# A change to a kernel

A Trainium2 kernel in Tile. Each change is traced through the code before it is run; then its result is given, and at the end why.

## The inputs

From the reference program:

~~~python
D_MODEL = 1024
BATCH = 1
SEQ = 1024
DEPTH = 1
N_HEADS = 16
HEAD_DIM = D_MODEL // N_HEADS
D_ATTN = N_HEADS * HEAD_DIM
BLOCK_Q = 128
SB_SCALE = HEAD_DIM ** -0.5
POOL_WINDOWS = (2, 4, 8, 16)
N_POOL_GROUPS = len(POOL_WINDOWS)
D_POOL = D_MODEL
POOL_GROUP_DIM = D_POOL // N_POOL_GROUPS
SPLITS = (D_ATTN, D_ATTN, D_ATTN, D_ATTN, D_POOL, D_POOL, D_MODEL, D_MODEL)
IN_COLS = sum(SPLITS)
EPS = 1e-6
kernel_name = "hybrid_stickbreak_pool_block"
_drawn_inputs = setup_inputs
def setup_inputs(seed: int = 0) -> dict:
    key = jax.random.key(seed)
    ks = jax.random.split(key, 13)
    f32 = jnp.float32
    nrm = lambda k, shape, s: jax.random.normal(k, shape, f32) * s
    return {
        "x": nrm(ks[0], (BATCH, SEQ, D_MODEL), 1.0),
        "c": nrm(ks[1], (BATCH, D_MODEL), 1.0),
        "norm_gain": 1.0 + nrm(ks[2], (DEPTH, D_MODEL), 0.05),
        "w_ada": nrm(ks[3], (DEPTH, D_MODEL, 3 * D_MODEL), 0.5 * D_MODEL ** -0.5),
        "b_ada": nrm(ks[4], (DEPTH, 3 * D_MODEL), 0.01),
        "w_in": nrm(ks[5], (DEPTH, D_MODEL, IN_COLS), D_MODEL ** -0.5),
        "pool_w": nrm(ks[6], (DEPTH, N_POOL_GROUPS, POOL_GROUP_DIM, POOL_GROUP_DIM), POOL_GROUP_DIM ** -0.5),
        "pool_scale": 1.0 + nrm(ks[7], (DEPTH, D_POOL), 0.1),
        "w_branch_a": nrm(ks[8], (DEPTH, D_ATTN, D_MODEL), D_ATTN ** -0.5),
        "w_branch_b": nrm(ks[9], (DEPTH, D_POOL, D_MODEL), D_POOL ** -0.5),
        "w_out": nrm(ks[10], (DEPTH, D_MODEL, D_MODEL), D_MODEL ** -0.5),
        "final_gain": 1.0 + nrm(ks[11], (D_MODEL,), 0.05),
    }
def setup_inputs(seed=0):
    import zlib
    import numpy as np
    out = dict(_drawn_inputs(seed))
    spreads = {}
    factors = {'norm_gain': 5.294, 'b_ada': 8.0, 'pool_scale': 5.329}
    for name, (base, spread) in spreads.items():
        noise = np.random.default_rng([zlib.crc32(name.encode()), seed]).standard_normal(out[name].shape)
        drawn = base * np.exp(spread * noise) if base else spread * noise
        out[name] = __import__('jax').numpy.asarray(drawn.astype(out[name].dtype))
    for name, factor in factors.items():
        out[name] = (out[name] * factor).astype(out[name].dtype)
    return out
~~~

## The kernel

This version passes the check below.

~~~python
from contextlib import ExitStack
import concourse.bass as bass
import concourse.tile as tile
from concourse import mybir
from concourse._compat import with_exitstack
from concourse.masks import make_identity
F32 = mybir.dt.float32
F32R = mybir.dt.float32r
AF = mybir.ActivationFunctionType
ALU = mybir.AluOpType
PSUM = bass.MemoryType.PSUM
P = 128
D = 1024
S = 1024
KB = D // P
NP = 8
HD = 64
EPS = 1e-6
WINDOWS = (2, 4, 8, 16)
CQ, CK, CV, CZA, CU, CZB, CMA, CMB = (8 * i for i in range(8))
@with_exitstack
def block_kernel(ctx, tc, a, out):
    nc = tc.nc
    v, act, gp = nc.vector, nc.scalar, nc.gpsimd
    def pool(name, **kw):
        return tc.tile_pool(name=name, bufs=1, reuse_waits="tile", **kw)
    const = ctx.enter_context(pool("const"))
    big = ctx.enter_context(pool("big"))
    wts = ctx.enter_context(pool("wts"))
    dram = ctx.enter_context(tc.tile_pool(name="dram", bufs=1, space=bass.MemoryType.DRAM))
    psp = ctx.enter_context(tc.tile_pool(name="psp", bufs=2, space=PSUM))
    def bank(tag, name):
        return psp.tile([P, 512], F32, tag=tag, name=name)
    ga_d = dram.tile([NP, P, S], F32, name="ga_d")
    sa_d = dram.tile([KB, P, S], F32, name="sa_d")
    mb_d = dram.tile([KB, P, S], F32, name="mb_d")
    ident = const.tile([P, P], F32, name="ident")
    make_identity(nc, ident)
    ones = const.tile([P, P], F32, name="ones")
    gp.memset(ones, 1.0)
    mhalf = const.tile([P, 8], F32, name="mhalf")
    gp.memset(mhalf, -0.5)
    vecs = const.tile([P, 40], F32, name="vecs")
    nc.sync.dma_start(vecs, a["vecs"])
    c_v, gain_v, psc_v = vecs[:, 0:8], vecs[:, 8:16], vecs[:, 16:24]
    bada_v = vecs[:, 24:40]
    def split(src, shape, pl, tag, bufs, hi_eng, lo_eng, name):
        hl = pl.tile([shape[0], 2] + list(shape[1:]), F32R, tag=tag, bufs=bufs, name=name)
        hi, lo = hl[:, 0], hl[:, 1]
        copy_to(hi_eng, hi, src)
        lo_eng.tensor_tensor(lo, src, hi.bitcast(F32), op=ALU.subtract)
        return hi, lo
    def copy_to(eng, dst, src):
        if eng is act:
            act.copy(dst, src)
        elif eng is gp:
            gp.tensor_scalar(dst, src, 1.0, 0.0, op0=ALU.mult, op1=ALU.add)
        else:
            v.tensor_copy(dst, src)
    def load_w(src, name, hi_eng, lo_eng):
        raw = wts.tile([P, KB, P], F32, tag="raw", bufs=2, name=name + "_raw")
        nc.sync.dma_start(raw.rearrange("p k c -> p (k c)"), src)
        return split(raw, [P, KB, P], wts, "whl", 2, hi_eng, lo_eng, name)
    def mm3(ps, whl, mhl, kbs, mov, first=True, last=True):
        (wh, wl), (mh, ml) = whl, mhl
        n = len(kbs)
        for i, kb in enumerate(kbs):
            for j, (w, m) in enumerate(((wh, mh), (wh, ml), (wl, mh))):
                nc.tensor.matmul(
                    ps, w[:, kb], mov(m, kb),
                    start=first and i == 0 and j == 0, stop=last and i == n - 1 and j == 2,
                )
    hT = big.tile([P, 2, KB, S], F32R, tag="hm", bufs=1, name="hT")
    h_hi, h_lo = hT[:, 0], hT[:, 1]
    with pool("init") as init:
        sig = const.tile([P, 8], F32, name="csig")
        act.activation(sig, c_v, AF.Sigmoid)
        sc = const.tile([P, 8], F32, name="csilu")
        v.tensor_mul(sc, c_v, sig)
        xs = []
        ssq = const.tile([P, 8], F32, name="ssq")
        for sb in range(8):
            x_sb = init.tile([P, D], F32, tag="x", bufs=8, name=f"x{sb}")
            nc.sync.dma_start(x_sb, a["x"][sb * P:(sb + 1) * P, :])
            xs.append(x_sb)
        acc = init.tile([P, 2 * D], F32, name="acc")
        for kb in range(KB):
            wa = init.tile([P, 2 * D], F32, tag="wa", bufs=3, name=f"wa{kb}")
            nc.sync.dma_start(wa, a["w_ada"][kb * P:(kb + 1) * P, 0:2 * D])
            if kb == 0:
                v.tensor_scalar_mul(acc, wa, sc[:, 0:1])
            else:
                v.scalar_tensor_tensor(acc, wa, sc[:, kb:kb + 1], acc, ALU.mult, ALU.add)
        rstd = const.tile([P, 8], F32, name="rstd")
        for sb in range(8):
            junk = init.tile([P, D], F32, tag="junk", bufs=1, name=f"junk{sb}")
            act.activation(junk, xs[sb], AF.Square, accum_out=ssq[:, sb:sb + 1])
            ms = init.tile([P, 1], F32, tag="ms", bufs=2, name=f"ms{sb}")
            gp.tensor_scalar(ms, ssq[:, sb:sb + 1], 1.0 / D, EPS, op0=ALU.mult, op1=ALU.add)
            gp.tensor_tensor(rstd[:, sb:sb + 1], ms, mhalf[:, 0:1], op=ALU.pow)
            act.mul(xs[sb], xs[sb], rstd[:, sb:sb + 1])
        mps = bank("av", "mps")
        for j in range(16):
            nc.tensor.matmul(mps[:, j:j + 1], acc[:, j * P:(j + 1) * P], ones[:, 0:1], start=True, stop=True)
        mod = const.tile([P, 16], F32, name="mod")
        v.tensor_add(mod, mps[:, 0:16], bada_v)
        aff = const.tile([P, 8], F32, name="aff")
        v.scalar_tensor_tensor(aff, mod[:, 8:16], 1.0, gain_v, ALU.add, ALU.mult)
        for sh in range(2):
            for kb in range(KB):
                pt = bank("tr", f"xt{sh}_{kb}")
                for i in range(4):
                    nc.tensor.transpose(pt[:, i * P:(i + 1) * P], xs[4 * sh + i][:, kb * P:(kb + 1) * P], ident)
                hf = init.tile([P, 512], F32, tag="hf", bufs=3, name=f"hf{sh}_{kb}")
                act.activation(hf, pt, AF.Identity, bias=mod[:, kb:kb + 1], scale=aff[:, kb:kb + 1])
                sl = slice(sh * 512, sh * 512 + 512)
                v.tensor_copy(h_hi[:, kb, sl], hf)
                v.tensor_sub(h_lo[:, kb, sl], hf, h_hi[:, kb, sl].bitcast(F32))
    def hmov(sh):
        return lambda m, kb: m[:, kb, sh * 512:sh * 512 + 512]
    def project(ct, name, use, he, le):
        whl = load_w(a["w_in"][ct], name, he, le)
        for sh in range(2):
            ps = bank("pj", f"{name}_{sh}")
            mm3(ps, whl, (h_hi, h_lo), range(KB), hmov(sh))
            use(sh, ps)
    with pool("pb") as pb:
        invn = pb.tile([P, 16], F32, name="invn")
        for j in range(16):
            gp.memset(invn[:, j:j + 1], 1.0 / (16 - j))
        gb = pb.tile([P, 2, KB, S], F32R, name="gb")
        for g, win in enumerate(WINDOWS):
            dhl = []
            for cb in range(2):
                j = 2 * g + cb
                u = pb.tile([P, S + 16], F32, tag="u", bufs=2, name=f"u{j}")
                v.memset(u[:, S:], 0.0)
                project(CU + j, f"wu{j}", lambda sh, ps: act.copy(u[:, sh * 512:sh * 512 + 512], ps), v, gp)
                cur, n, step = u, S + 16, 1
                while step < win:
                    nxt = pb.tile([P, S + 16], F32, tag="win", bufs=2, name=f"win{j}_{step}")
                    n -= step
                    v.tensor_add(nxt[:, :n], cur[:, :n], cur[:, step:step + n])
                    cur, step = nxt, 2 * step
                t0 = S - win + 1
                d = pb.tile([P, S], F32, tag="win", bufs=2, name=f"d{j}")
                v.scalar_tensor_tensor(d[:, :t0], cur[:, :t0], 1.0 / win, u[:, :t0], ALU.mult, ALU.subtract)
                tl = pb.tile([P, 16], F32, tag="tl", bufs=2, name=f"tl{j}")
                v.tensor_mul(tl[:, :win - 1], cur[:, t0:S], invn[:, 16 - win + 1:])
                v.tensor_sub(d[:, t0:], tl[:, :win - 1], u[:, t0:S])
                dhl.append(split(d, [P, S], pb, "dhl", 3, v, v, f"dhl{j}"))
            praw = pb.tile([P, 2, 256], F32, tag="praw", bufs=1, name=f"praw{g}")
            nc.sync.dma_start(praw, a["pool_w"][g].rearrange("(k p) d -> p k d", p=P))
            ph, pl_ = split(praw, [P, 2, 256], pb, "phl", 1, v, v, f"phl{g}")
            for ob in range(2):
                j = 2 * g + ob
                zs = pb.tile([P, S], F32, tag="zs", bufs=2, name=f"zs{j}")
                def silu(sh, ps):
                    z = zs[:, sh * 512:sh * 512 + 512]
                    act.activation(z, ps, AF.Sigmoid)
                    v.tensor_mul(z, ps, z)
                project(CZB + j, f"wzb{j}", silu, v, gp)
                for sh in range(2):
                    sl = slice(sh * 512, sh * 512 + 512)
                    ps = bank("tr", f"pool{j}_{sh}")
                    for cb in range(2):
                        (dh, dl) = dhl[cb]
                        oc = slice(ob * P, ob * P + P)
                        for i, (w, m) in enumerate(((ph, dh), (ph, dl), (pl_, dh))):
                            nc.tensor.matmul(ps, w[:, cb, oc], m[:, sl], start=cb == 0 and i == 0, stop=cb == 1 and i == 2)
                    z = zs[:, sl]
                    v.scalar_tensor_tensor(z, ps, psc_v[:, j:j + 1], z, ALU.mult, ALU.mult)
                    act.copy(gb[:, 0, j, sl], z)
                    v.tensor_sub(gb[:, 1, j, sl], z, gb[:, 0, j, sl].bitcast(F32))
        for j in range(KB):
            sm = pb.tile([P, S], F32, tag="zs", bufs=2, name=f"sm{j}")
            project(CMB + j, f"wmb{j}", lambda sh, ps: act.activation(sm[:, sh * 512:sh * 512 + 512], ps, AF.Sigmoid), v, gp)
            whl = load_w(a["w_branch_b"][j], f"wb{j}", v, gp)
            for sh in range(2):
                ps = bank("pj", f"pb{j}_{sh}")
                mm3(ps, whl, (gb[:, 0], gb[:, 1]), range(KB), hmov(sh))
                s = sm[:, sh * 512:sh * 512 + 512]
                v.tensor_mul(s, ps, s)
            nc.sync.dma_start(mb_d[j], sm)
    with pool("at") as at:
        def project_pair(p):
            qs, kh, kl = [], None, None
            qs = [at.tile([P, S], F32R, tag=f"q{h}", bufs=2, name=f"q{p}_{h}") for h in range(2)]
            kh = at.tile([P, 2, S], F32R, tag="kh", bufs=2, name=f"kh{p}")
            kl = at.tile([P, S], F32R, tag="kl", bufs=2, name=f"kl{p}")
            vv = at.tile([P, 8, 2, 2, HD], F32R, tag="vv", bufs=2, name=f"vv{p}")
            za = at.tile([P, S], F32, tag="za", bufs=2, name=f"za{p}")
            def use_q(sh, ps):
                sl = slice(sh * 512, sh * 512 + 512)
                for h in range(2):
                    r, o = slice(64 * h, 64 * h + 64), slice(64 - 64 * h, 128 - 64 * h)
                    act.copy(qs[h][r, sl], ps[r])
                    v.tensor_sub(qs[h][o, sl], ps[r], qs[h][r, sl].bitcast(F32))
            def use_k(sh, ps):
                sl = slice(sh * 512, sh * 512 + 512)
                for h in range(2):
                    r, o = slice(64 * h, 64 * h + 64), slice(64 - 64 * h, 128 - 64 * h)
                    act.copy(kh[r, h, sl], ps[r])
                    v.tensor_sub(kl[r, sl], ps[r], kh[r, h, sl].bitcast(F32))
                    nc.sync.dma_start(kh[o, h, sl].bitcast(F32), kh[r, h, sl].bitcast(F32))
            def use_v(sh, ps):
                vt = at.tile([P, 512], F32, tag="vt", bufs=2, name=f"vt{p}_{sh}")
                act.copy(vt, ps)
                pt = bank("tr", f"vtr{p}_{sh}")
                for i in range(4):
                    nc.tensor.transpose(pt[:, i * P:(i + 1) * P], vt[:, i * P:(i + 1) * P], ident)
                src = pt.rearrange("p (b h d) -> p b h d", b=4, h=2)
                hi, lo = (vv[:, 4 * sh:4 * sh + 4, :, i, :] for i in range(2))
                act.copy(hi, src)
                v.tensor_sub(lo, src, hi.bitcast(F32))
            def use_za(sh, ps):
                z = za[:, sh * 512:sh * 512 + 512]
                act.activation(z, ps, AF.Sigmoid)
                v.tensor_mul(z, ps, z)
            project(CQ + p, f"wq{p}", use_q, v, gp)
            project(CK + p, f"wk{p}", use_k, v, gp)
            project(CV + p, f"wv{p}", use_v, v, gp)
            project(CZA + p, f"wza{p}", use_za, v, gp)
            return qs, kh, kl, vv, za
        def project_ma(j):
            sa = at.tile([P, S], F32, tag="sa", bufs=1, name=f"sa{j}")
            project(CMA + j, f"wma{j}", lambda sh, ps: act.activation(sa[:, sh * 512:sh * 512 + 512], ps, AF.Sigmoid), v, gp)
            nc.sync.dma_start(sa_d[j], sa)
        def attend(p, st):
            qs, kh, kl, vv, za = st
            for h in range(2):
                r = slice(64 * h, 64 * h + 64)
                for t in range(4):
                    rows = []
                    for qb in (2 * t, 2 * t + 1):
                        n0 = qb * P
                        W = S - n0
                        om = at.tile([P, S], F32, tag="om", bufs=3, name=f"om{p}_{h}_{qb}")
                        be = at.tile([P, S], F32, tag="be", bufs=4, name=f"be{p}_{h}_{qb}")
                        nch = (W + 511) // 512
                        b0 = 0
                        for i in range(nch):
                            n = -(-((W - b0) // P) // (nch - i)) * P
                            zp = bank("z", f"z{p}_{h}_{qb}_{i}")
                            ks = slice(n0 + b0, n0 + b0 + n)
                            qsl = slice(n0, n0 + P)
                            nc.tensor.matmul(zp[:, :n], qs[h][:, qsl], kh[:, h, ks], start=True, stop=False)
                            nc.tensor.matmul(zp[:, :n], qs[h][r, qsl], kl[r, ks], start=False, stop=True)
                            act.activation(om[:, b0:b0 + n], zp[:, :n], AF.Sigmoid, scale=-0.125)
                            act.activation(be[:, b0:b0 + n], zp[:, :n], AF.Sigmoid, scale=0.125)
                            b0 += n
                        for tl, fill in ((om, 1.0), (be, 0.0)):
                            gp.affine_select(out=tl[:, :P], in_=tl[:, :P], pattern=[[1, P]], compare_op=ALU.is_gt, fill=fill, base=0, channel_multiplier=-1)
                        v.tensor_tensor_scan(om[:, :W], om[:, :W], om[:, :W], 1.0, ALU.mult, ALU.min)
                        v.tensor_mul(be[:, 1:W], be[:, 1:W], om[:, :W - 1])
                        rows.append(be)
                    av = bank("av", f"av{p}_{h}_{t}")[:, :256]
                    k0 = 2 * t
                    steps = []
                    for kp in range(t, 4):
                        pt = bank("tr", f"wt{p}_{h}_{t}_{kp}")
                        blocks = []
                        off = 0
                        for kb in (2 * kp, 2 * kp + 1):
                            qn = min(2, kb - k0 + 1)
                            for i in range(qn):
                                col = (kb - k0 - i) * P
                                nc.tensor.transpose(pt[:, off + i * P:off + (i + 1) * P], rows[i][:, col:col + P], ident)
                            blocks.append((kb, off, qn * P))
                            off += qn * P
                        wt = at.tile([P, 2, 512], F32R, tag="wt", bufs=3, name=f"wt{p}_{h}_{t}_{kp}")
                        act.copy(wt[:, 0, :off], pt[:, :off])
                        v.tensor_sub(wt[:, 1, :off], pt[:, :off], wt[:, 0, :off].bitcast(F32))
                        if kp == t:
                            blocks.reverse()
                        for kb, o, n in blocks:
                            for i in range(2):
                                steps.append((vv[:, kb, h], wt[:, i, o:o + n], n))
                    for i, (st_, mv, n) in enumerate(steps):
                        nc.tensor.matmul(av[:, :n], st_.rearrange("p a d -> p (a d)"), mv, start=i == 0, stop=i == len(steps) - 1)
                    sl = slice(t * 256, t * 256 + 256)
                    tp = at.tile([P, 256], F32, tag="tp", bufs=2, name=f"tp{p}_{h}_{t}")
                    act.copy(tp[r], av[64:128])
                    v.tensor_add(tp[r], av[0:64], tp[r])
                    v.tensor_mul(za[r, sl], tp[r], za[r, sl])
            nc.sync.dma_start(ga_d[p], za)
        st = project_pair(0)
        for p in range(NP):
            attend(p, st)
            if p + 1 < NP:
                st = project_pair(p + 1)
            project_ma(p)
    with pool("fin") as fin:
        gacc = fin.tile([P, D], F32, name="gacc")
        for kb in range(KB):
            wg = fin.tile([P, D], F32, tag="ld", bufs=2, name=f"wg{kb}")
            nc.sync.dma_start(wg, a["w_ada"][kb * P:(kb + 1) * P, 2 * D:])
            if kb == 0:
                v.tensor_scalar_mul(gacc, wg, sc[:, 0:1])
            else:
                v.scalar_tensor_tensor(gacc, wg, sc[:, kb:kb + 1], gacc, ALU.mult, ALU.add)
        bg = fin.tile([P, D], F32, name="bg")
        nc.sync.dma_start(bg, a["b_gate"].broadcast_to([P, D]))
        fg = fin.tile([P, D], F32, name="fg")
        nc.sync.dma_start(fg, a["final_gain"].broadcast_to([P, D]))
        for hf in range(2):
            sl = slice(hf * 512, hf * 512 + 512)
            ps = bank("av", f"gate{hf}")
            nc.tensor.matmul(ps, ones, gacc[:, sl], start=True, stop=True)
            v.tensor_add(bg[:, sl], ps, bg[:, sl])
        m_all = big.tile([P, 2, KB, S], F32R, tag="hm", bufs=1, name="m_all")
        for sh in range(2):
            sl = slice(sh * 512, sh * 512 + 512)
            ga = []
            for p in range(NP):
                g_ = fin.tile([P, 512], F32, tag="graw", bufs=3, name=f"graw{sh}_{p}")
                nc.sync.dma_start(g_, ga_d[p][:, sl])
                ga.append(split(g_, [P, 512], fin, "k4", 14, act, gp, f"ga{sh}_{p}"))
            for j in range(KB):
                whl = load_w(a["w_branch_a"][j], f"wa{sh}_{j}", act, gp)
                s_ = fin.tile([P, 512], F32, tag="s_", bufs=2, name=f"s{sh}_{j}")
                nc.sync.dma_start(s_, sa_d[j][:, sl])
                m_ = fin.tile([P, 512], F32, tag="m_", bufs=2, name=f"m{sh}_{j}")
                nc.sync.dma_start(m_, mb_d[j][:, sl])
                ps = bank("pj", f"pa{sh}_{j}")
                n = 0
                for p in range(NP):
                    for w, m in ((whl[0], ga[p][0]), (whl[0], ga[p][1]), (whl[1], ga[p][0])):
                        nc.tensor.matmul(ps, w[:, p], m, start=n == 0, stop=n == 23)
                        n += 1
                v.tensor_mul(s_, ps, s_)
                v.tensor_add(m_, m_, s_)
                act.copy(m_all[:, 0, j, sl], m_)
                v.tensor_sub(m_all[:, 1, j, sl], m_, m_all[:, 0, j, sl].bitcast(F32))
        ys = {}
        for sh in range(2):
            for hf in range(2):
                cl = slice(hf * 512, hf * 512 + 512)
                tags = ("z", "z", "tr", "tr") if hf == 0 else ("pj", "pj", "av", "av")
                pss = [bank(tags[i], f"o{sh}_{hf}_{i}") for i in range(4)]
                for kb in range(KB):
                    wr = fin.tile([P, 512], F32, tag="wor", bufs=2, name=f"wor{sh}_{hf}_{kb}")
                    nc.sync.dma_start(wr, a["w_out"][kb * P:(kb + 1) * P, cl])
                    wh, wl = split(wr, [P, 512], fin, "k4", 14, act, gp, f"wo{sh}_{hf}_{kb}")
                    for i in range(4):
                        ss = slice((4 * sh + i) * P, (4 * sh + i + 1) * P)
                        mh, ml = m_all[:, 0, kb, ss], m_all[:, 1, kb, ss]
                        for n, (l, r_) in enumerate(((mh, wh), (mh, wl), (ml, wh))):
                            nc.tensor.matmul(pss[i], l, r_, start=kb == 0 and n == 0, stop=kb == KB - 1 and n == 2)
                for i in range(4):
                    sb = 4 * sh + i
                    if hf == 0:
                        y = ys[sb] = fin.tile([P, D], F32, tag="k4", bufs=14, name=f"y{sb}")
                        nc.sync.dma_start(y, a["x"][sb * P:(sb + 1) * P, :])
                    y = ys[sb]
                    t_ = fin.tile([P, 512], F32, tag="t_", bufs=3, name=f"t{sb}_{hf}")
                    v.tensor_mul(t_, pss[i], bg[:, cl])
                    gp.tensor_add(y[:, cl], y[:, cl], t_)
                    if hf == 1:
                        q = fin.tile([P, 4], F32, tag="qq", bufs=2, name=f"qq{sb}")
                        o = fin.tile([P, D], F32, tag="k4", bufs=14, name=f"o{sb}")
                        act.activation(o, y, AF.Square, accum_out=q[:, 0:1])
                        gp.tensor_scalar(q[:, 1:2], q[:, 0:1], 1.0 / D, EPS, op0=ALU.mult, op1=ALU.add)
                        gp.tensor_tensor(q[:, 2:3], q[:, 1:2], mhalf[:, 0:1], op=ALU.pow)
                        v.scalar_tensor_tensor(o, y, q[:, 2:3], fg, ALU.mult, ALU.mult)
                        nc.sync.dma_start(out[sb * P:(sb + 1) * P, :], o)
def kernel(x, c, norm_gain, w_ada, b_ada, w_in, pool_w, pool_scale,
           w_branch_a, w_branch_b, w_out, final_gain):
    import numpy as np
    import concourse.bacc as bacc
    from concourse.bass_utils import run_bass_kernel_spmd
    def cols(t):
        return np.asarray(t).reshape(-1, P).T
    def col_tiles(w):
        w = np.asarray(w)
        k, n = w.shape
        t = w.reshape(k // P, P, n // P, P).transpose(2, 1, 0, 3)
        return np.ascontiguousarray(t).reshape(n // P, P, k)
    b = np.asarray(b_ada)[0]
    arrays = {
        "x": np.ascontiguousarray(np.asarray(x)[0, ::-1]),
        "vecs": np.ascontiguousarray(np.concatenate(
            [cols(np.asarray(c)[0]), cols(np.asarray(norm_gain)[0]), cols(np.asarray(pool_scale)[0]), cols(b[:2 * D])], axis=1)),
        "b_gate": np.ascontiguousarray(b[2 * D:][None]),
        "final_gain": np.ascontiguousarray(np.asarray(final_gain)[None]),
        "w_ada": np.ascontiguousarray(np.asarray(w_ada)[0]),
        "w_in": col_tiles(np.asarray(w_in)[0]),
        "pool_w": np.ascontiguousarray(np.asarray(pool_w)[0]),
        "w_branch_a": col_tiles(np.asarray(w_branch_a)[0]),
        "w_branch_b": col_tiles(np.asarray(w_branch_b)[0]),
        "w_out": np.ascontiguousarray(np.asarray(w_out)[0]),
    }
    nc = bacc.Bacc("TRN2", target_bir_lowering=False, num_devices=1)
    aps = {k: nc.dram_tensor(f"in_{k}", t.shape, F32, kind="ExternalInput").ap() for k, t in arrays.items()}
    out = nc.dram_tensor("out_y", (S, D), F32, kind="ExternalOutput").ap()
    with tile.TileContext(nc, schedule_with_timeline_sim=True) as tc:
        block_kernel(tc, aps, out)
    r = run_bass_kernel_spmd(nc, [{f"in_{k}": t for k, t in arrays.items()}], core_ids=[0])
    y = np.asarray(r.results[0]["out_y"])
    return np.ascontiguousarray(y[::-1])[None]
~~~

## The check

Each version is built for the chip and then run in the instruction-level simulator with its race detector on. The run must end, and the outputs must be finite and agree with the reference within bounds. A version can fail by a data race, a semaphore race, a deadlock, NaN or inf, wrong values, a read of memory that it has not written, or a refusal by the build. The simulator fills memory that was never written with NaN and refuses most reads of bytes that still belong to an earlier tile. Tile gives a tile its slot at its first write; tiles of one tag take their slots in the order in which the code first writes them, while other ready work may be reordered; a deadlock over slots is found when the kernel is built. The race detector takes semaphore waits and drains, with what follows from them, as order. Queue order serves between TensorE's matmuls and transposes, except in the row-tile case below; on another engine it does not order a compute instruction's write after an earlier compute instruction's read, whatever the distance. It also counts as data races, when nothing orders them, two engines on one PSUM bank and 32-partition quadrant, reads included; two matmuls from different row tiles of one tiling mode into one bank and quadrant; and two Pool instructions in which different Q7 cores both read or both write the same 16 partitions, the cores being counted from each operand's start partition. A wait on an engine's compute instruction covers its earlier compute instructions. Most reads of SBUF or PSUM bytes last written under another tensor's name are refused, padding included.

## Change 1, to the kernel above

~~~diff
--- before.py
+++ after.py
@@ -33,6 +33,7 @@
         return psp.tile([P, 512], F32, tag=tag, name=name)
     ga_d = dram.tile([NP, P, S], F32, name="ga_d")
     sa_d = dram.tile([KB, P, S], F32, name="sa_d")
+    sb_d = dram.tile([KB, P, S], F32, name="sb_d")
     mb_d = dram.tile([KB, P, S], F32, name="mb_d")
     ident = const.tile([P, P], F32, name="ident")
     make_identity(nc, ident)
@@ -72,50 +73,6 @@
                 )
     hT = big.tile([P, 2, KB, S], F32R, tag="hm", bufs=1, name="hT")
     h_hi, h_lo = hT[:, 0], hT[:, 1]
-    with pool("init") as init:
-        sig = const.tile([P, 8], F32, name="csig")
-        act.activation(sig, c_v, AF.Sigmoid)
-        sc = const.tile([P, 8], F32, name="csilu")
-        v.tensor_mul(sc, c_v, sig)
-        xs = []
-        ssq = const.tile([P, 8], F32, name="ssq")
-        for sb in range(8):
-            x_sb = init.tile([P, D], F32, tag="x", bufs=8, name=f"x{sb}")
-            nc.sync.dma_start(x_sb, a["x"][sb * P:(sb + 1) * P, :])
-            xs.append(x_sb)
-        acc = init.tile([P, 2 * D], F32, name="acc")
-        for kb in range(KB):
-            wa = init.tile([P, 2 * D], F32, tag="wa", bufs=3, name=f"wa{kb}")
-            nc.sync.dma_start(wa, a["w_ada"][kb * P:(kb + 1) * P, 0:2 * D])
-            if kb == 0:
-                v.tensor_scalar_mul(acc, wa, sc[:, 0:1])
-            else:
-                v.scalar_tensor_tensor(acc, wa, sc[:, kb:kb + 1], acc, ALU.mult, ALU.add)
-        rstd = const.tile([P, 8], F32, name="rstd")
-        for sb in range(8):
-            junk = init.tile([P, D], F32, tag="junk", bufs=1, name=f"junk{sb}")
-            act.activation(junk, xs[sb], AF.Square, accum_out=ssq[:, sb:sb + 1])
-            ms = init.tile([P, 1], F32, tag="ms", bufs=2, name=f"ms{sb}")
-            gp.tensor_scalar(ms, ssq[:, sb:sb + 1], 1.0 / D, EPS, op0=ALU.mult, op1=ALU.add)
-            gp.tensor_tensor(rstd[:, sb:sb + 1], ms, mhalf[:, 0:1], op=ALU.pow)
-            act.mul(xs[sb], xs[sb], rstd[:, sb:sb + 1])
-        mps = bank("av", "mps")
-        for j in range(16):
-            nc.tensor.matmul(mps[:, j:j + 1], acc[:, j * P:(j + 1) * P], ones[:, 0:1], start=True, stop=True)
-        mod = const.tile([P, 16], F32, name="mod")
-        v.tensor_add(mod, mps[:, 0:16], bada_v)
-        aff = const.tile([P, 8], F32, name="aff")
-        v.scalar_tensor_tensor(aff, mod[:, 8:16], 1.0, gain_v, ALU.add, ALU.mult)
-        for sh in range(2):
-            for kb in range(KB):
-                pt = bank("tr", f"xt{sh}_{kb}")
-                for i in range(4):
-                    nc.tensor.transpose(pt[:, i * P:(i + 1) * P], xs[4 * sh + i][:, kb * P:(kb + 1) * P], ident)
-                hf = init.tile([P, 512], F32, tag="hf", bufs=3, name=f"hf{sh}_{kb}")
-                act.activation(hf, pt, AF.Identity, bias=mod[:, kb:kb + 1], scale=aff[:, kb:kb + 1])
-                sl = slice(sh * 512, sh * 512 + 512)
-                v.tensor_copy(h_hi[:, kb, sl], hf)
-                v.tensor_sub(h_lo[:, kb, sl], hf, h_hi[:, kb, sl].bitcast(F32))
     def hmov(sh):
         return lambda m, kb: m[:, kb, sh * 512:sh * 512 + 512]
     def project(ct, name, use, he, le):
@@ -124,6 +81,89 @@
             ps = bank("pj", f"{name}_{sh}")
             mm3(ps, whl, (h_hi, h_lo), range(KB), hmov(sh))
             use(sh, ps)
+    def sigmoid_out(pl, dst, name):
+        def use(sh, ps):
+            sg = pl.tile([P, 512], F32, tag="sg", bufs=3, name=f"{name}_sg{sh}")
+            act.activation(sg, ps, AF.Sigmoid)
+            nc.sync.dma_start(dst[:, sh * 512:sh * 512 + 512], sg)
+        return use
+    with pool("init") as init:
+        sig = const.tile([P, 8], F32, name="csig")
+        act.activation(sig, c_v, AF.Sigmoid)
+        sc = const.tile([P, 8], F32, name="csilu")
+        v.tensor_mul(sc, c_v, sig)
+        mod = [init.tile([P, 2], F32, name=f"mod{kb}") for kb in range(KB)]
+        aff = [init.tile([P, 1], F32, name=f"aff{kb}") for kb in range(KB)]
+        xs = [init.tile([P, D], F32, name=f"x{sb}") for sb in range(8)]
+        def load_x(sb):
+            nc.sync.dma_start(xs[sb], a["x"][sb * P:(sb + 1) * P, :])
+        def norm_x(sb):
+            st = init.tile([P, 4], F32, tag="st", bufs=4, name=f"st{sb}")
+            junk = init.tile([P, D], F32, tag="junk", bufs=1, name=f"junk{sb}")
+            act.activation(junk, xs[sb], AF.Square, accum_out=st[:, 0:1])
+            gp.tensor_scalar(st[:, 1:2], st[:, 0:1], 1.0 / D, EPS, op0=ALU.mult, op1=ALU.add)
+            gp.tensor_tensor(st[:, 2:3], st[:, 1:2], mhalf[:, 0:1], op=ALU.pow)
+            v.tensor_scalar_mul(xs[sb], xs[sb], st[:, 2:3])
+        def modulation(kb):
+            wa = init.tile([P, KB, 2 * P], F32, tag="wa", bufs=3, name=f"wa{kb}")
+            nc.sync.dma_start(wa.rearrange("p k c -> p (k c)"), a["w_mod"][kb])
+            acc = init.tile([P, 2 * P], F32, tag="acc", bufs=2, name=f"acc{kb}")
+            v.tensor_scalar_mul(acc, wa[:, 0], sc[:, 0:1])
+            for k in range(1, KB):
+                v.scalar_tensor_tensor(acc, wa[:, k], sc[:, k:k + 1], acc, ALU.mult, ALU.add)
+            mps = bank("av", f"mps{kb}")
+            for i in range(2):
+                nc.tensor.matmul(mps[:, i:i + 1], acc[:, i * P:(i + 1) * P], ones[:, 0:1], start=True, stop=True)
+            v.tensor_add(mod[kb], mps[:, 0:2], bada_v[:, 2 * kb:2 * kb + 2])
+            v.scalar_tensor_tensor(aff[kb], mod[kb][:, 1:2], 1.0, gain_v[:, kb:kb + 1], ALU.add, ALU.mult)
+        def make_h(sh, kb):
+            pt = bank("tr", f"xt{sh}_{kb}")
+            for i in range(4):
+                nc.tensor.transpose(pt[:, i * P:(i + 1) * P], xs[4 * sh + i][:, kb * P:(kb + 1) * P], ident)
+            hf = init.tile([P, 512], F32, tag="hf", bufs=3, name=f"hf{sh}_{kb}")
+            act.activation(hf, pt, AF.Identity, bias=mod[kb][:, 0:1], scale=aff[kb])
+            sl = slice(sh * 512, sh * 512 + 512)
+            v.tensor_copy(h_hi[:, kb, sl], hf)
+            v.tensor_sub(h_lo[:, kb, sl], hf, h_hi[:, kb, sl].bitcast(F32))
+        NF, NA = 7, 5
+        tags = ("pj", "pj", "z", "z", "av")
+        def first_w(i):
+            raw = wts.tile([P, KB, P], F32, tag="raw", bufs=2, name=f"wmb{i}_raw")
+            nc.sync.dma_start(raw.rearrange("p k c -> p (k c)"), a["w_in"][CMB + i])
+            pl, tag, n = (init, "whl0", NA) if i < NA else (wts, "whl", 2)
+            return split(raw, [P, KB, P], pl, tag, n, act, gp, f"wmb{i}")
+        use = [sigmoid_out(init, sb_d[i], f"mb{i}") for i in range(NF)]
+        for sb in range(4):
+            load_x(sb)
+            norm_x(sb)
+        whl, accs = [], [bank(t, f"mba{i}") for i, t in enumerate(tags)]
+        h = (h_hi, h_lo)
+        for kb in range(KB):
+            modulation(kb)
+            make_h(0, kb)
+            if kb < NA:
+                whl.append(first_w(kb))
+                for k in range(kb):
+                    mm3(accs[kb], whl[kb], h, [k], hmov(0), first=k == 0, last=False)
+            for i in range(min(kb + 1, NA)):
+                mm3(accs[i], whl[i], h, [kb], hmov(0), first=kb == 0, last=kb == KB - 1)
+        for i in range(NA):
+            use[i](0, accs[i])
+        for i in range(NA, NF):
+            whl.append(first_w(i))
+        for sb in range(4, 8):
+            load_x(sb)
+            norm_x(sb)
+        for i in range(NA, NF):
+            ps = bank("pj", f"mb{i}_0")
+            mm3(ps, whl[i], h, range(KB), hmov(0))
+            use[i](0, ps)
+        for kb in range(KB):
+            make_h(1, kb)
+        for i in reversed(range(NF)):
+            ps = bank("pj", f"mb{i}_1")
+            mm3(ps, whl[i], h, range(KB), hmov(1))
+            use[i](1, ps)
     with pool("pb") as pb:
         invn = pb.tile([P, 16], F32, name="invn")
         for j in range(16):
@@ -174,7 +214,10 @@
                     v.tensor_sub(gb[:, 1, j, sl], z, gb[:, 0, j, sl].bitcast(F32))
         for j in range(KB):
             sm = pb.tile([P, S], F32, tag="zs", bufs=2, name=f"sm{j}")
-            project(CMB + j, f"wmb{j}", lambda sh, ps: act.activation(sm[:, sh * 512:sh * 512 + 512], ps, AF.Sigmoid), v, gp)
+            if j < NF:
+                nc.sync.dma_start(sm, sb_d[j])
+            else:
+                project(CMB + j, f"wmb{j}", lambda sh, ps: act.activation(sm[:, sh * 512:sh * 512 + 512], ps, AF.Sigmoid), v, gp)
             whl = load_w(a["w_branch_b"][j], f"wb{j}", v, gp)
             for sh in range(2):
                 ps = bank("pj", f"pb{j}_{sh}")
@@ -223,9 +266,7 @@
             project(CZA + p, f"wza{p}", use_za, v, gp)
             return qs, kh, kl, vv, za
         def project_ma(j):
-            sa = at.tile([P, S], F32, tag="sa", bufs=1, name=f"sa{j}")
-            project(CMA + j, f"wma{j}", lambda sh, ps: act.activation(sa[:, sh * 512:sh * 512 + 512], ps, AF.Sigmoid), v, gp)
-            nc.sync.dma_start(sa_d[j], sa)
+            project(CMA + j, f"wma{j}", sigmoid_out(at, sa_d[j], f"ma{j}"), v, gp)
         def attend(p, st):
             qs, kh, kl, vv, za = st
             for h in range(2):
@@ -289,33 +330,50 @@
             attend(p, st)
             if p + 1 < NP:
                 st = project_pair(p + 1)
-            project_ma(p)
+            if p < 4:
+                project_ma(p)
+        for j in range(4, KB):
+            project_ma(j)
     with pool("fin") as fin:
-        gacc = fin.tile([P, D], F32, name="gacc")
-        for kb in range(KB):
-            wg = fin.tile([P, D], F32, tag="ld", bufs=2, name=f"wg{kb}")
-            nc.sync.dma_start(wg, a["w_ada"][kb * P:(kb + 1) * P, 2 * D:])
-            if kb == 0:
-                v.tensor_scalar_mul(gacc, wg, sc[:, 0:1])
-            else:
-                v.scalar_tensor_tensor(gacc, wg, sc[:, kb:kb + 1], gacc, ALU.mult, ALU.add)
+        def k4(shape, name, dt=F32):
+            return fin.tile(shape, dt, tag="k4", bufs=23, name=name)
         bg = fin.tile([P, D], F32, name="bg")
         nc.sync.dma_start(bg, a["b_gate"].broadcast_to([P, D]))
         fg = fin.tile([P, D], F32, name="fg")
         nc.sync.dma_start(fg, a["final_gain"].broadcast_to([P, D]))
-        for hf in range(2):
-            sl = slice(hf * 512, hf * 512 + 512)
-            ps = bank("av", f"gate{hf}")
-            nc.tensor.matmul(ps, ones, gacc[:, sl], start=True, stop=True)
-            v.tensor_add(bg[:, sl], ps, bg[:, sl])
-        m_all = big.tile([P, 2, KB, S], F32R, tag="hm", bufs=1, name="m_all")
-        for sh in range(2):
+        wo = big.tile([P, 2, KB, D], F32R, tag="hm", bufs=1, name="wo")
+        def load_ga(sh):
             sl = slice(sh * 512, sh * 512 + 512)
             ga = []
             for p in range(NP):
-                g_ = fin.tile([P, 512], F32, tag="graw", bufs=3, name=f"graw{sh}_{p}")
+                g_ = fin.tile([P, 512], F32, tag="graw", bufs=2, name=f"graw{sh}_{p}")
                 nc.sync.dma_start(g_, ga_d[p][:, sl])
-                ga.append(split(g_, [P, 512], fin, "k4", 14, act, gp, f"ga{sh}_{p}"))
+                ga.append(split(g_, [P, 512], fin, "k4", 23, act, v, f"ga{sh}_{p}"))
+            return ga
+        def load_gate():
+            gacc = k4([P, D], "gacc")
+            for kb in range(KB):
+                wg = k4([P, D], f"wg{kb}")
+                nc.sync.dma_start(wg, a["w_gate"][kb * P:(kb + 1) * P, :])
+                if kb == 0:
+                    v.tensor_scalar_mul(gacc, wg, sc[:, 0:1])
+                else:
+                    v.scalar_tensor_tensor(gacc, wg, sc[:, kb:kb + 1], gacc, ALU.mult, ALU.add)
+            for hf in range(2):
+                sl = slice(hf * 512, hf * 512 + 512)
+                ps = bank("z", f"gate{hf}")
+                nc.tensor.matmul(ps, ones, gacc[:, sl], start=True, stop=True)
+                v.tensor_add(bg[:, sl], ps, bg[:, sl])
+        def load_wo():
+            for kb in range(KB):
+                wr = k4([P, D], f"wor{kb}")
+                nc.sync.dma_start(wr, a["w_out"][kb * P:(kb + 1) * P, :])
+                act.copy(wo[:, 0, kb], wr)
+                gp.tensor_sub(wo[:, 1, kb], wr, wo[:, 0, kb].bitcast(F32))
+        for sh in range(2):
+            sl = slice(sh * 512, sh * 512 + 512)
+            ga = load_ga(sh)
+            ms = []
             for j in range(KB):
                 whl = load_w(a["w_branch_a"][j], f"wa{sh}_{j}", act, gp)
                 s_ = fin.tile([P, 512], F32, tag="s_", bufs=2, name=f"s{sh}_{j}")
@@ -330,40 +388,36 @@
                         n += 1
                 v.tensor_mul(s_, ps, s_)
                 v.tensor_add(m_, m_, s_)
-                act.copy(m_all[:, 0, j, sl], m_)
-                v.tensor_sub(m_all[:, 1, j, sl], m_, m_all[:, 0, j, sl].bitcast(F32))
-        ys = {}
-        for sh in range(2):
-            for hf in range(2):
-                cl = slice(hf * 512, hf * 512 + 512)
-                tags = ("z", "z", "tr", "tr") if hf == 0 else ("pj", "pj", "av", "av")
-                pss = [bank(tags[i], f"o{sh}_{hf}_{i}") for i in range(4)]
-                for kb in range(KB):
-                    wr = fin.tile([P, 512], F32, tag="wor", bufs=2, name=f"wor{sh}_{hf}_{kb}")
-                    nc.sync.dma_start(wr, a["w_out"][kb * P:(kb + 1) * P, cl])
-                    wh, wl = split(wr, [P, 512], fin, "k4", 14, act, gp, f"wo{sh}_{hf}_{kb}")
-                    for i in range(4):
-                        ss = slice((4 * sh + i) * P, (4 * sh + i + 1) * P)
-                        mh, ml = m_all[:, 0, kb, ss], m_all[:, 1, kb, ss]
-                        for n, (l, r_) in enumerate(((mh, wh), (mh, wl), (ml, wh))):
-                            nc.tensor.matmul(pss[i], l, r_, start=kb == 0 and n == 0, stop=kb == KB - 1 and n == 2)
-                for i in range(4):
-                    sb = 4 * sh + i
-                    if hf == 0:
-                        y = ys[sb] = fin.tile([P, D], F32, tag="k4", bufs=14, name=f"y{sb}")
-                        nc.sync.dma_start(y, a["x"][sb * P:(sb + 1) * P, :])
-                    y = ys[sb]
-                    t_ = fin.tile([P, 512], F32, tag="t_", bufs=3, name=f"t{sb}_{hf}")
-                    v.tensor_mul(t_, pss[i], bg[:, cl])
-                    gp.tensor_add(y[:, cl], y[:, cl], t_)
-                    if hf == 1:
-                        q = fin.tile([P, 4], F32, tag="qq", bufs=2, name=f"qq{sb}")
-                        o = fin.tile([P, D], F32, tag="k4", bufs=14, name=f"o{sb}")
-                        act.activation(o, y, AF.Square, accum_out=q[:, 0:1])
-                        gp.tensor_scalar(q[:, 1:2], q[:, 0:1], 1.0 / D, EPS, op0=ALU.mult, op1=ALU.add)
-                        gp.tensor_tensor(q[:, 2:3], q[:, 1:2], mhalf[:, 0:1], op=ALU.pow)
-                        v.scalar_tensor_tensor(o, y, q[:, 2:3], fg, ALU.mult, ALU.mult)
-                        nc.sync.dma_start(out[sb * P:(sb + 1) * P, :], o)
+                ms.append(split(m_, [P, 512], fin, "k4", 23, v, v, f"mhl{sh}_{j}"))
+            if sh == 0:
+                load_wo()
+                load_gate()
+            for i in range(4):
+                sb = 4 * sh + i
+                ss = slice(i * P, (i + 1) * P)
+                y = k4([P, D], f"y{sb}")
+                nc.sync.dma_start(y, a["x"][sb * P:(sb + 1) * P, :])
+                o = k4([P, D], f"o{sb}")
+                q = fin.tile([P, 8], F32, tag="qq", bufs=2, name=f"qq{sb}")
+                for hf in range(2):
+                    cl = slice(hf * 512, hf * 512 + 512)
+                    ps = bank(("z", "av", "tr")[(2 * sb + hf) % 3], f"o{sb}_{hf}")
+                    n = 0
+                    for kb in range(KB):
+                        mh, ml = ms[kb][0][:, ss], ms[kb][1][:, ss]
+                        for l, w in ((mh, wo[:, 0, kb, cl]), (mh, wo[:, 1, kb, cl]), (ml, wo[:, 0, kb, cl])):
+                            nc.tensor.matmul(ps, l, w, start=n == 0, stop=n == 23)
+                            n += 1
+                    v.tensor_mul(o[:, cl], ps, bg[:, cl])
+                    v.tensor_add(y[:, cl], y[:, cl], o[:, cl])
+                    act.activation(o[:, cl], y[:, cl], AF.Square, accum_out=q[:, hf:hf + 1])
+                gp.tensor_add(q[:, 2:3], q[:, 0:1], q[:, 1:2])
+                gp.tensor_scalar(q[:, 3:4], q[:, 2:3], 1.0 / D, EPS, op0=ALU.mult, op1=ALU.add)
+                gp.tensor_tensor(q[:, 4:5], q[:, 3:4], mhalf[:, 0:1], op=ALU.pow)
+                for hf in range(2):
+                    cl = slice(hf * 512, hf * 512 + 512)
+                    v.scalar_tensor_tensor(o[:, cl], y[:, cl], q[:, 4:5], fg[:, cl], ALU.mult, ALU.mult)
+                    nc.sync.dma_start(out[sb * P:(sb + 1) * P, cl], o[:, cl])
 def kernel(x, c, norm_gain, w_ada, b_ada, w_in, pool_w, pool_scale,
            w_branch_a, w_branch_b, w_out, final_gain):
     import numpy as np
@@ -377,13 +431,17 @@
         t = w.reshape(k // P, P, n // P, P).transpose(2, 1, 0, 3)
         return np.ascontiguousarray(t).reshape(n // P, P, k)
     b = np.asarray(b_ada)[0]
+    wm = np.asarray(w_ada)[0]
+    w_mod = wm[:, :2 * D].reshape(KB, P, 2, KB, P).transpose(3, 1, 0, 2, 4)
+    b_mod = b[:2 * D].reshape(2, KB, P).transpose(2, 1, 0).reshape(P, 2 * KB)
     arrays = {
         "x": np.ascontiguousarray(np.asarray(x)[0, ::-1]),
         "vecs": np.ascontiguousarray(np.concatenate(
-            [cols(np.asarray(c)[0]), cols(np.asarray(norm_gain)[0]), cols(np.asarray(pool_scale)[0]), cols(b[:2 * D])], axis=1)),
+            [cols(np.asarray(c)[0]), cols(np.asarray(norm_gain)[0]), cols(np.asarray(pool_scale)[0]), b_mod], axis=1)),
         "b_gate": np.ascontiguousarray(b[2 * D:][None]),
         "final_gain": np.ascontiguousarray(np.asarray(final_gain)[None]),
-        "w_ada": np.ascontiguousarray(np.asarray(w_ada)[0]),
+        "w_mod": np.ascontiguousarray(w_mod).reshape(KB, P, 2 * D),
+        "w_gate": np.ascontiguousarray(wm[:, 2 * D:]),
         "w_in": col_tiles(np.asarray(w_in)[0]),
         "pool_w": np.ascontiguousarray(np.asarray(pool_w)[0]),
         "w_branch_a": col_tiles(np.asarray(w_branch_a)[0]),
~~~

### Trace

1. Diff, in order.
 - DRAM tile `sb_d` is added.
 - The `init` block moves below `project`, and `sigmoid_out` (tag "sg", 3 slots of 2 KiB) is added.
 - `init` now has per-`kb` `mod`/`aff`, per-block `xs`, `st`, `wa` (3 × 8 KiB), `acc` (2 × 1 KiB) and `whl0` (5 × 8 KiB).
 - Five accumulators are held on banks pj, pj, z, z, av while `h` is built. Seven CMB projections go to `sb_d`.
 - `pb` reads `sb_d` for `j < NF`.
 - `project_ma` uses "sg", and its calls 4 to 7 move after the loop.
 - `fin`: k4 grows to 23 slots, `wo` takes tag "hm", and outputs are formed per half.
 - Host: `b_mod`, `w_mod` and `w_gate` replace the old layouts.

2. Space in `init`, in bytes.
 - const: 512+512+32+160+32+32 = 1280. big: 65536. wts: 8192+16384 = 24576. Together 91392.
 - init: xs 32768, junk 4096, wa 24576, acc 2048, hf 6144, whl0 40960, sg 6144. At 32 bytes per small slot, st is 128, mod 256, aff 256. Sum 117376.
 - Total 208768, against 208 KiB = 212992 usable as the Trainium skill gives it for SBUF.
 - `pb`, unchanged, holds 65536+8320+8320+128+24576+2048+4096+8192+64 = 121280. With 91392 that is 212672, still below the limit, and const shrank.
 - `at` has sa 4096 → sg 6144: 118784+91392 = 210176.
 - `fin`: 94208+8192+4096+4096+4096+64 = 114752, total 206144. All four fit.

3. Host layout. `reshape(KB, P, 2, KB, P).transpose(3, 1, 0, 2, 4)` gives (kb, p, k, s, c). So `wa[:, k]` is 256 columns: 128 of shift, then 128 of scale, for contraction rows k·128+p. `sc[:, k:k + 1]` holds c in the same row order. `b_mod` is (P, KB, 2), so column 2kb+s matches `bada_v[:, 2 * kb:2 * kb + 2]`. `mod[kb][:, 0:1]` is the bias and `[:, 1:2]` enters `aff`, as the old columns kb and 8+kb did. Values agree.

4. `mps{kb}`: two one-column matmuls, both `start=True`. The second clears the bank's written-bits but not column 0's data, and nothing accumulates there afterwards. V reads both columns after both writes. No harm.

5. Early accumulation, trips by hand.
 - kb=0: `whl[0]`, no catch-up; `accs[0]` gets block 0 with first=True.
 - kb=1: catch-up k=0 into `accs[1]` with first=True, then block 1 into accs 0 and 1 with first=False.
 - kb=4: catch-up k=0..3 into `accs[4]`, first at k=0, then block 4 into all five.
 - kb=5..7: `min(kb + 1, NA)` = 5; last=True at kb=7.
 Each bank sees one start and 24 products. Open groups sit in five different banks, so no start clears another's bits.

6. Does the av tag lock up? First writes on av run mps0..mps4, accs[4], mps5, mps6, mps7. `accs[4]` holds one bank until kb=7, leaving one for mps5..7. Strict rotation would put mps6 on the held bank, and `accs[4]` needs h block 6, hence mps6: a cycle. But Tile allocates slots from a pool of free ones, so mps6 takes the bank mps5 gave back after `v.tensor_add(mod[kb], ...)`. mps5 must follow the first write of `accs[4]`, which needs only h block 0 and `whl[4]`, neither dependent on mps5. Under free-pool allocation the chain moves.

7. Other tags there.
 - pj: accs 0 and 1 take both; `mb5_0` comes after `use[i](0, accs[i])`.
 - z: accs 2 and 3 are freed likewise.
 - tr: only `xt` tiles.
 - whl0: five tiles in five slots. wmb5 and wmb6 take both whl slots; `wu0` follows the reversed loop, which finishes 6 then 5 before 4..0.
 - raw is read only by its own split, so two slots suffice.
 - sg frees after its DMA.

8. `xs`, `mod` and `aff` have no tag and bufs=1. Could they share one slot? Were all eight x tiles on one slot, x1 would wait for x0, whose transposes sit beside x1's, and the build would find a deadlock over slots. In a list comprehension there is no plain variable for a default tag; each tile has its own `name=`. Distinct names point to distinct tags. The printed lines do not show the builder's rule further, so this stays a residual risk.

9. Operands. `scale=aff[kb]` passes a [P,1] tile where a slice stood before. Tiles are passed whole elsewhere and support `rearrange` and slicing, so it should lower as the per-partition pointer that ScalarE accepts. `gp.tensor_sub(wo[:, 1, kb], wr, ...)` is SBUF only, legal for Pool. `v.tensor_mul(o[:, cl], ps, bg[:, cl])` has one PSUM input, within VectorE's limit. Matmul operands `ms` and `wo` are F32R written by ACT, V or Pool, as before.

10. First reads. Columns 0:512 of `h` are written by `make_h(0, kb)` before the mm3 on that block. Columns 512: are written by all of `make_h(1, kb)` before the reversed loop. `xs[4..7]` are loaded and normalised before `make_h(1, ...)`. `st` columns 0, 1, 2 are each written before their read; column 3 is never read. `sb_d[0..6]` receives both halves before `sm` loads it; j=7 still projects. `sa_d[4..7]` is written after the attend loop and before `fin` reads it. The DRAM tiles have tracked dependencies, as `sa_d` had.

11. Removed accesses: nothing else used `rstd`, `ssq`, or the wide `mod`/`aff`, and `a["w_ada"]` has no remaining reader. Tile emits new waits from the new accesses, so no hand-written wait was lost.

12. `fin` slots. sh=0: ga takes 8 of k4 and ms 8, leaving 7. wor0..6 fill them; wor7 takes a slot freed by wor0 or by ga, whose last readers (branch-a matmuls) come earlier in code. gacc plus wg0..7 flow the same way. Then ms (8) + four y/o pairs (8) + next ga (8) = 24 against 23: the last ga waits for an o or y, whose release needs the sh=0 matmuls, `wo`, `bg`, `fg` and the `q` values. No cycle. `wo` waits for hT, whose last reader is `project_ma(7)`, independent of `wo`.

13. Output: 24 products per bank with n==0 start and n==23 stop. `q[:, 0:1]` and `q[:, 1:2]` are separate half sums, added on Pool, so the mean is over 1024. The Square result in `o[:, cl]` is overwritten and never read. `gate{hf}` updates `bg` before the first output multiply. Pool's q operations all start at partition 0, so core k touches the same 16 partitions each time, and Tile adds the waits.

14. Weighing. No certain fault was found. The riskiest new access is `mps6` on av beside the held `accs[4]`, closed by free-pool allocation and by `v.tensor_add(mod[kb], mps[:, 0:2], ...)` releasing the other bank. Second is the tag of the unnamed-tag list tiles, closed by their distinct names. If either reading is wrong, a slot deadlock would come first. The forecast is a pass.

Verdict before the run: it passes the check (chance of passing: 80 in 100).

### Result

The version passed the check.

## Why change 1 passed

A near version was refused by the build:

~~~text
ValueError: Not enough space for pool "init" with 130.125 kb per partition, max_allocated=0 in MemoryType.SB. There was 118.09375 kb per partition left
  Pool allocated at kernel.py:90
  line 454, in kernel: block_kernel(tc, aps, out)
~~~

From that version to this one:

~~~diff
--- before.py
+++ after.py
@@ -93,6 +93,6 @@
         sc = const.tile([P, 8], F32, name="csilu")
         v.tensor_mul(sc, c_v, sig)
-        mod = [const.tile([P, 2], F32, name=f"mod{kb}") for kb in range(KB)]
-        aff = [const.tile([P, 1], F32, name=f"aff{kb}") for kb in range(KB)]
+        mod = [init.tile([P, 2], F32, name=f"mod{kb}") for kb in range(KB)]
+        aff = [init.tile([P, 1], F32, name=f"aff{kb}") for kb in range(KB)]
         xs = [init.tile([P, D], F32, name=f"x{sb}") for sb in range(8)]
         def load_x(sb):
@@ -131,5 +131,6 @@
             raw = wts.tile([P, KB, P], F32, tag="raw", bufs=2, name=f"wmb{i}_raw")
             nc.sync.dma_start(raw.rearrange("p k c -> p (k c)"), a["w_in"][CMB + i])
-            return split(raw, [P, KB, P], init, "whl0", NF, act, gp, f"wmb{i}")
+            pl, tag, n = (init, "whl0", NA) if i < NA else (wts, "whl", 2)
+            return split(raw, [P, KB, P], pl, tag, n, act, gp, f"wmb{i}")
         use = [sigmoid_out(init, sb_d[i], f"mb{i}") for i in range(NF)]
         for sb in range(4):
@@ -160,5 +161,5 @@
         for kb in range(KB):
             make_h(1, kb)
-        for i in range(NF):
+        for i in reversed(range(NF)):
             ps = bank("pj", f"mb{i}_1")
             mm3(ps, whl[i], h, range(KB), hmov(1))
~~~

The tightest place is SBUF space, and two edits keep it inside.

Counting the near version's `init` from the code, seven `whl0` slots are 7 × 8192 = 57344 bytes. Eight x tiles, `junk`, three `wa`, two `acc`, three `hf`, three `sg` and four `st` add 75904. The sum, 133248 bytes, is exactly the message's 130.125 KiB; only 118.09375 KiB (120928 bytes) was left.

The line `pl, tag, n = (init, "whl0", NA) if i < NA else (wts, "whl", 2)` keeps five slots and puts weights 5 and 6 into the `whl` slots that `wts` already owns. With `mod` and `aff` added, `init` is 117376 bytes, 114.625 KiB.

The move of `mod` and `aff` out of `const` matters for the next pool. `pb` needs 121280 bytes, 352 more than the 120928 left in the near version, so `pb` would not have fitted either (not run). Sixteen 32-byte slots give back 512 bytes: 121440 left, 160 to spare.

The deciding rule, that a pool's slots must fit the remaining partition space, comes from the message. `accs[4]` holding one `av` bank is safe because each `mps{kb}` is released by `v.tensor_add(mod[kb], mps[:, 0:2], ...)`, and the other bank can serve again. The near run does not test that.

On a chip. No chip run of this version is shown, and a pass in the simulator leaves that open.

The trace in hindsight. The forecast was right. Step 2 decided it: its 117376 for `init` is confirmed, since the same counting gives the near message's 130.125 KiB exactly. The message leaves 160 bytes less than step 2's 212992 minus the visible tiles implies; the printed lines do not show where they go, and every pool still fits, `pb` by 160 bytes rather than 320. Steps 6 and 8 rested partly on a guess about the builder. The near message settles step 8: eight separate x tiles are needed to reach 130.125 KiB. The pass settles that step 6's bank wait does not lock at build.

To carry over. When weights or constants move between pools to be held longer, add up bytes for every later pool too: a few hundred bytes left in a long-lived pool can refuse a pool that the change never touches.
